# A change to a kernel

A Trainium2 kernel in Tile. Each change is traced through the code before it is run; then its result is given, and at the end why.

## The inputs

From the reference program:

~~~python
D_MODEL = 1024
BATCH = 1
SEQ = 2048
DEPTH = 1
GRID_W = 64
CTX_LEN = 256
RMS_EPS = 1e-6
N_BRANCH = 3
F_WIDTH = D_MODEL // 4
F_GROUPS = 4
F_GROUP_DIM = F_WIDTH // F_GROUPS
S5_WIDTH = D_MODEL // 4
S5_GROUP_DIM = 16
S5_GROUPS = S5_WIDTH // S5_GROUP_DIM
S5_STATE = 64
S5_DT_MIN = 1e-3
S5_DT_MAX = 1e-1
NA_WIDTH = D_MODEL // 2
NA_HEAD_DIM = 64
NA_HEADS = NA_WIDTH // NA_HEAD_DIM
NA_KH = 8
NA_KW = 16
D_FF = 4 * D_MODEL
OFF_S5 = F_WIDTH
OFF_Q = OFF_S5 + S5_WIDTH
OFF_K = OFF_Q + NA_WIDTH
OFF_V = OFF_K + NA_WIDTH
OFF_G = OFF_V + NA_WIDTH
IN_WIDTH = OFF_G + N_BRANCH * D_MODEL
kernel_name = "hybrid_fnet_s5_natten_diffusion_block"
~~~

The reference program's inputs, by name, type and shape:

~~~text
x: float32 [1, 2048, 1024]
c: float32 [1, 1024]
ctx: float32 [1, 256, 1024]
c_ctx: float32 [1024]
w_mod: float32 [1, 1024, 6144]
b_mod: float32 [1, 6144]
g_norm1: float32 [1, 1024]
g_norm2: float32 [1, 1024]
w_in: float32 [1, 1024, 5120]
w_br_a: float32 [1, 256, 1024]
w_br_b: float32 [1, 256, 1024]
w_br_c: float32 [1, 512, 1024]
w_out: float32 [1, 1024, 1024]
s5_lam_re: float32 [1, 2, 16, 64]
s5_lam_im: float32 [1, 2, 16, 64]
s5_log_dt: float32 [1, 2, 16]
s5_b_re: float32 [1, 2, 16, 64, 16]
s5_b_im: float32 [1, 2, 16, 64, 16]
s5_c_re: float32 [1, 2, 16, 16, 64]
s5_c_im: float32 [1, 2, 16, 16, 64]
s5_d: float32 [1, 16, 16]
s5_w_glu: float32 [1, 256, 256]
na_rpb: float32 [1, 8, 15, 31]
w_ff1: float32 [1, 1024, 4096]
w_ff2: float32 [1, 4096, 1024]
g_final: float32 [1024]
~~~

## The kernel

This version passes the check below. Parts that the changes do not touch are left out, as marked.

~~~python
import math
from contextlib import ExitStack
import numpy as np
import concourse.bass as bass
import concourse.tile as tile
from concourse import mybir
from concourse._compat import with_exitstack
from concourse.masks import make_identity
F32 = mybir.dt.float32
F32R = mybir.dt.float32r
I32 = mybir.dt.int32
AF = mybir.ActivationFunctionType
OP = mybir.AluOpType
AX = mybir.AxisListType
PSUM = bass.MemoryType.PSUM
DRAM = bass.MemoryType.DRAM
P = 128
D = 1024
KT = D // P
S = 2048
CTX = 256
HALF = 1024
NB = 512
FF = 4096
# ... lines 25 to 32 left out
def constants():
# ... lines 34 to 54 left out
    for g in range(2):
        s = slice(g * 64, g * 64 + 64)
# ... lines 57 to 79 left out
def f32(t):
    return t.bitcast(F32)
@with_exitstack
def block_kernel(ctx: ExitStack, tc: tile.TileContext, I, out, C, stages=None, taps=None):
# ... lines 84 to 86 left out
    pool = lambda name, bufs=1, **kw: tc.tile_pool(name=name, bufs=bufs, **kw)
    dram = ctx.enter_context(pool("dram", space=DRAM))
    ps = ctx.enter_context(pool("ps", space=PSUM))
    const = ctx.enter_context(pool("const"))
    def psum(tag, shape=(P, NB), dt=F32):
        return ps.tile(list(shape), dt, name="ps_" + tag, tag=tag, bufs=PSB[tag])
    ud = dram.tile([256, 8, 320], F32, name="ud")
    zd = dram.tile([P, 16, 256], F32, name="zd")
    qd = dram.tile([8, P, S], F32, name="qd")
    kd = dram.tile([512, S + CTX], F32, name="kd")
    vd = dram.tile([8, P, 18, 64], F32, name="vd")
    hxd = dram.tile([KT, 2, P, HALF], F32, name="hxd")
    gd = dram.tile([3 * D, S], F32, name="gd")
    fad = dram.tile([256, S], F32, name="fad")
    sbd = dram.tile([256, 8, 256], F32, name="sbd")
    ncd = dram.tile([512, S], F32, name="ncd")
    rsd = dram.tile([8, S], F32, name="rsd")
    rid = dram.tile([8, S], F32, name="rid")
    kkd = dram.tile([2, 16, 16, 8, 16], F32, name="kkd")
    s5g = dram.tile([256, 8, 256], F32, name="s5g")
    rpd = dram.tile([120, 64, P], F32, name="rpd")
    gtd = dram.tile([2, D], F32, name="gtd")
    lmd = dram.tile([P, 512], F32, name="lmd")
    ld = dram.tile([8, P, 2, 256], F32, name="ld")
# ... lines 111 to 116 stand in the diff
    make_identity(nc, ident)
    ones = const.tile([P, P], F32, name="ones")
    nc.gpsimd.memset(ones, 1.0)
    half_neg = const.tile([P, 16], F32, name="half_neg")
    nc.gpsimd.memset(half_neg, -0.5)
    with tc.high_priority():
        vrow = const.tile([80, P], F32, name="vrow")
        nc.sync.dma_start(vrow[0:8], I["c"].rearrange("o (k p) -> (o k) p", p=P))
        nc.sync.dma_start(vrow[8:16], I["c_ctx"].rearrange("(k p) -> k p", p=P))
        nc.scalar.dma_start(vrow[16:24], I["g_norm1"].rearrange("o (k p) -> (o k) p", p=P))
        nc.scalar.dma_start(vrow[24:32], I["g_norm2"].rearrange("o (k p) -> (o k) p", p=P))
        nc.scalar.dma_start(vrow[32:80], I["b_mod"].rearrange("o (k p) -> (o k) p", p=P))
        pt = psum("t")
        nc.tensor.transpose(pt[:, 0:80], vrow, ident[0:80, 0:80])
        vcol = const.tile([P, 80], F32, name="vcol")
        nc.vector.tensor_copy(vcol, pt[:, 0:80])
        th = const.tile([P, 16], F32, name="th")
        nc.scalar.activation(th, vcol[:, 0:16], AF.Tanh, scale=0.5)
        nc.vector.scalar_tensor_tensor(th, th, 1.0, vcol[:, 0:16], op0=OP.add, op1=OP.mult)
        scol = const.tile([P, KT, 2], F32, name="scol")
        nc.vector.tensor_scalar(scol.rearrange("p k s -> p s k"), th.rearrange("p (s k) -> p s k", s=2),
                                0.5, None, op0=OP.mult)
    g1c = vcol[:, 16:24]
    g2c = vcol[:, 24:32]
    def splitw(raw, hi, lo, hi_eng="act", lo_eng="dve"):
        if hi_eng == "act":
            nc.scalar.activation(hi, raw, AF.Copy)
        else:
# ... lines 145 to 154 stand in the diff
        nc.scalar.activation(junk, xt, AF.Square, accum_out=st[:, 0:1])
        nc.vector.tensor_scalar(st[:, 1:2], st[:, 0:1], 1.0 / n, 1e-6, op0=OP.mult, op1=OP.add)
        nc.gpsimd.tensor_tensor(st[:, 2:3], st[:, 1:2], half_neg[:, 0:1], op=OP.pow)
        return st[:, 2:3]
    def norm_group(sb, tiles, which, hx, c0):
        n = len(tiles) * P
        for k in range(KT):
            pt = psum("t")
            for i, t in enumerate(tiles):
                nc.tensor.transpose(pt[:, i * P:(i + 1) * P], t[:, k * P:(k + 1) * P], ident)
            tmp = sb.tile([P, NB], F32, name="tmpT", bufs=3)
            sc, sh = (t[k][:, which:which + 1] for t in (acol, bcol))
            if k % 2:
                nc.scalar.activation(tmp[:, :n], pt[:, :n], AF.Identity, scale=sc, bias=sh)
            else:
                nc.vector.tensor_scalar(tmp[:, :n], pt[:, :n], sc, sh, op0=OP.mult, op1=OP.add)
            hi, lo = (t[:, c0:c0 + n] for t in hx[k])
            nc.scalar.activation(hi, tmp[:, :n], AF.Copy)
            nc.vector.tensor_tensor(lo, tmp[:, :n], f32(hi), op=OP.subtract)
    wst = ctx.enter_context(ExitStack())
    wp = wst.enter_context(pool("wp"))
    ev = wst.enter_context(pool("ev"))
    loads = []
    def wunit(cols, lo_eng="dve"):
        raw = wp.tile([P, KT, P], F32, name="wraw", bufs=2)
        loads.append(nc.sync.dma_start(raw, cols.rearrange("(k p) c -> p k c", p=P)).ins)
        hi = wp.tile([P, KT, P], F32R, name="whi", bufs=2)
        lo = wp.tile([P, KT, P], F32R, name="wlo", bufs=2)
        splitw(raw, hi, lo, lo_eng=lo_eng)
        return hi, lo
    acol = [const.tile([P, 2], F32, name=f"acol{c}") for c in range(KT)]
    bcol = [const.tile([P, 2], F32, name=f"bcol{c}") for c in range(KT)]
    a2 = const.tile([P, KT], F32, name="a2")
    b2 = const.tile([P, KT], F32, name="b2")
    dcol = const.tile([P, 16], F32, name="dcol")
    on_dve = (2,5)
    def modulation(m1, c):
        wm = m1.tile([P, KT, 2, P], F32, name="wm", bufs=6)
        for s in range(2):
            lm = nc.sync.dma_start(wm[:, :, s], I["w_mod"][0, :, s * D + c * P:s * D + (c + 1) * P].rearrange(
                "(k p) n -> p k n", p=P))
        pt = psum("t")
        if c in on_dve:
            acc = m1.tile([P, 2, 256], F32, name="macc", bufs=2)
            for w in range(2):
                for k in range(KT):
# ... lines 201 to 205 left out
        else:
            po = psum("g")
            for k in range(KT):
                nc.tensor.matmul(po[0:2, 0:256], scol[:, k], wm[:, k].rearrange("p s n -> p (s n)"),
                                 start=k == 0, stop=k == KT - 1)
            row = m1.tile([2, 256], F32, name="mrow", bufs=2)
            nc.scalar.activation(row, po[0:2, 0:256], AF.Copy)
        for s, dst in ((0, bcol[c]), (1, acol[c])):
# ... lines 214 to 217 left out
            else:
                nc.tensor.transpose(pt[:, s * 2:s * 2 + 2], row[:, s * P:(s + 1) * P], ident[0:2, 0:2])
# ... lines 220 to 222 left out
    def hx_tiles(pl, w, nm):
        return [tuple(pl.tile([P, w], F32R, name=f"{nm}{e}{k}") for e in "hl") for k in range(KT)]
# ... lines 225 to 227 left out
    def reload():
        hx = hx_tiles(hxp, HALF, "hx")
        for k in range(KT):
# ... lines 231 to 233 left out
    def products(wh, wl, blocks, kouter):
        def one(pt, blk, k):
            c0, w, hx, tok = blk
            h, l = hx[k]
            mm3(pt[:, :w], wh[:, k], wl[:, k], h[:, c0:c0 + w], l[:, c0:c0 + w], k == 0, k == KT - 1)
        if kouter:
            pts = [psum("g") for _ in blocks]
            for k in range(KT):
                for pt, blk in zip(pts, blocks):
                    one(pt, blk, k)
            for pt, blk in zip(pts, blocks):
                yield pt, blk[1], blk[3]
        else:
            for blk in blocks:
                pt = psum("g")
                for k in range(KT):
                    one(pt, blk, k)
                yield pt, blk[1], blk[3]
    def of_half(hx, half):
        return [(b * NB, NB, hx, half * HALF + b * NB) for b in range(2)]
    def a_unit(kind, n, blocks, lo_eng="dve", kouter=False):
        off = {"f": 0, "u": 256, "q": 512, "k": 1024, "v": 1536}[kind] + n * P
        wh, wl = wunit(w_in[:, off:off + P], lo_eng)
        for pt, w, tok in products(wh, wl, blocks, kouter):
            o = pt[:, :w]
            if kind == "u":
                nch = w // 8
                t = ev.tile([P, 8, 64], F32, name="ev", bufs=3)
                nc.scalar.activation(t[:, :, :nch], o.rearrange("p (c t) -> p t c", t=8), AF.Copy)
# ... lines 263 to 265 left out
            elif kind == "k":
                t = ev.tile([P, NB], F32, name="ev", bufs=3)
                nc.scalar.activation(t[:, :w], o, AF.Copy)
                nc.scalar.dma_start(kd[n * P:(n + 1) * P, tok:tok + w], t[:, :w])
            elif kind == "q":
                qh = ev.tile([P, NB], F32R, name="ev", bufs=3)
                ql = ev.tile([P, NB], F32R, name="ev", bufs=3)
                nc.scalar.activation(qh, o, AF.Copy, scale=0.125)
                nc.vector.scalar_tensor_tensor(ql, o, 0.125, f32(qh), op0=OP.mult, op1=OP.subtract)
                for hh2 in range(2):
                    s = slice(hh2 * 64, hh2 * 64 + 64)
                    nc.scalar.dma_start(qd[2 * n + hh2, 0:64, tok:tok + w], f32(qh)[s])
                    nc.scalar.dma_start(qd[2 * n + hh2, 64:128, tok:tok + w], f32(ql)[s])
            else:
                t = ev.tile([P, NB], F32, name="ev", bufs=3)
                nc.scalar.activation(t[:, :w], o, AF.Copy)
                p2 = psum("o")
                for i in range(w // P):
                    nc.tensor.transpose(p2[:, i * P:(i + 1) * P], t[:, i * P:(i + 1) * P], ident)
                t2 = ev.tile([P, NB], F32, name="ev", bufs=3)
                nc.scalar.activation(t2[:, :w], p2[:, :w], AF.Copy)
                if kind == "f":
                    for i in range(w // P):
                        a = tok // P + i
                        nc.scalar.dma_start(
                            zd[a * 8:(a + 1) * 8, :, n * P:(n + 1) * P].rearrange("i j c -> j i c"),
                            t2[:, i * P:(i + 1) * P])
                else:
                    for hh2 in range(2):
                        nc.scalar.dma_start(
                            vd[2 * n + hh2, :, tok // P:(tok + w) // P, :],
                            t2[:, :w].rearrange("p (a h c) -> p h a c", h=2, c=64)[:, hh2])
    def gate(n, hx, half, kouter=False):
        wh, wl = wunit(w_in[:, 2048 + n * P:2048 + (n + 1) * P])
        for pt, w, tok in products(wh, wl, of_half(hx, half), kouter):
            t = ev.tile([P, NB], F32, name="ev", bufs=3)
            nc.scalar.activation(t, pt, AF.Tanh, scale=0.5)
            nc.scalar.dma_start(gd[n * P:(n + 1) * P, tok:tok + NB], t)
    with pool("pa", side="right") as pa:
        hx0 = hx_tiles(pa, HALF, "hxa")
        hc = hx_tiles(pa, CTX, "hc")
        def load(px, src, row0, nt, bufs=4):
            tiles = []
            for i in range(nt):
                xt = px.tile([P, D], F32, name="xt", bufs=bufs)
                nc.sync.dma_start(xt, src[0, row0 + i * P:row0 + (i + 1) * P, :])
                r = rms_tile(px, xt, D)
                nc.vector.tensor_scalar(xt, xt, r, None, op0=OP.mult)
                tiles.append(xt)
            return tiles
        with tc.high_priority(), pool("m1") as m1, pool("px", side="right") as px:
            for c in range(KT):
                lm = modulation(m1, c)
                if c == 4:
                    with tc.issue_after(lm):
                        t0 = load(px, I["x"], 0, 4, 8)
            with tc.issue_after(lm):
                t1 = load(px, I["x"], 512, 4, 8)
            norm_group(px, t0, 0, hx0, 0)
            norm_group(px, t1, 0, hx0, 512)
            norm_group(px, load(px, I["ctx"], 0, 2, 8), 1, hc, 0)
# ... lines 327 to 336 left out
        for _ in prep5:
# ... lines 338 to 340 left out
        hx1 = hx_tiles(hxp, HALF, "hx")
        with pool("px", side="right") as px:
            for c0 in (0, 512):
                norm_group(px, load(px, I["x"], HALF + c0, 4), 0, hx1, c0)
        m2s = ExitStack()
        m2 = m2s.enter_context(pool("m2"))
        for part in range(8):
            base = 2048 + part * NB
            acc = m2.tile([P, NB], F32, name="acc", bufs=1)
            for k in range(KT):
                wm = m2.tile([P, NB], F32, name="wm2", bufs=3)
                nc.sync.dma_start(wm, I["w_mod"][0, k * P:(k + 1) * P, base:base + NB])
# ... lines 353 to 356 left out
            if part in (0, 1, 6, 7):
                row = m2.tile([1, NB], F32, name="row", bufs=1)
                nc.sync.dma_start(row, I["b_mod"][:, base:base + NB])
                pt = psum("t")
# ... lines 361 to 363 left out
            else:
                pt = psum("t")
                for k in range(4):
                    nc.tensor.matmul(pt[:, k:k + 1], acc[:, k * P:(k + 1) * P], ones[:, 0:1], start=True, stop=True)
                h = slice(part % 2 * 4, part % 2 * 4 + 4)
                bm = vcol[:, 32 + base // P:36 + base // P]
                if part < 4:
                    nc.vector.tensor_tensor(b2[:, h], pt[:, 0:4], bm, op=OP.add)
# ... lines 372 to 376 left out
        pt = psum("t")
# ... lines 378 to 384 left out
        pt = psum("t")
# ... lines 386 to 409 left out
    with pool("gl", side="right") as gl:
        wr = gl.tile([P, 2, 256], F32, name="wgr")
        nc.sync.dma_start(wr, I["s5_w_glu"][0].rearrange("(k p) n -> p k n", p=P))
        wh = gl.tile([P, 2, 256], F32R, name="wgh")
        wl = gl.tile([P, 2, 256], F32R, name="wgl")
        splitw(wr, wh, wl)
        for b in range(4):
            t = slice(2 * b, 2 * b + 2)
            G = gl.tile([P, 2, 2, 256], F32, name="G", bufs=2)
# ... lines 419 to 446 left out
    for _ in m:
        pass
    if taps is not None:
        taps(dict(scratch, a2=a2, b2=b2, gtd=gtd))
def fourier(g, ft):
    nc, psum, mm3, C = g.nc, g.psum, g.mm3, g.C
    zd, fad, ident = g.zd, g.fad, g.ident
# ... lines 454 to 460 left out
    for ch in range(2):
        A = ft.tile([P, 2, 10, P], F32, name="ftA")
        for jj in range(8):
# ... lines 464 to 468 left out
            wh = ft.tile([P, 2, 256], F32R, name="fwh", bufs=2)
            wl = ft.tile([P, 2, 256], F32R, name="fwl", bufs=2)
# ... lines 471 to 482 left out
        def turn(n):
# ... lines 484 to 588 left out
    v.tensor_tensor(cs, c0, a, op=OP.mult)
    v.tensor_tensor(b, s0, m1, op=OP.mult)
    v.tensor_tensor(cs, cs, b, op=OP.subtract)
    v.tensor_tensor(cs, cs, sg, op=OP.mult)
def cmul(v, tmp, ore, oim, ar, ai, br, bi):
    v.tensor_tensor(ore, ar, br, op=OP.mult)
    v.tensor_tensor(tmp, ai, bi, op=OP.mult)
    v.tensor_tensor(ore, ore, tmp, op=OP.subtract)
    v.tensor_tensor(oim, ar, bi, op=OP.mult)
    v.tensor_tensor(tmp, ai, br, op=OP.mult)
    v.tensor_tensor(oim, oim, tmp, op=OP.add)
def cmul_neg(v, tmp, ore, oim, ar, ai, br, nbi):
    v.tensor_tensor(ore, ar, br, op=OP.mult)
    v.tensor_tensor(tmp, ai, nbi, op=OP.mult)
    v.tensor_tensor(ore, ore, tmp, op=OP.add)
    v.tensor_tensor(oim, ar, nbi, op=OP.mult)
    v.tensor_tensor(tmp, ai, br, op=OP.mult)
    v.tensor_tensor(oim, oim, tmp, op=OP.subtract)
def s5_prep(g):
    nc, tc, pool, psum, I = g.nc, g.tc, g.pool, g.psum, g.I
    ident, kkd, lmd, ld, cd, dcol = g.ident, g.kkd, g.lmd, g.ld, g.cd, g.dcol
    v = nc.vector
    with pool("s5") as sp:
# ... lines 612 to 615 left out
        with pool("s5p") as pp:
# ... lines 617 to 631 left out
            xr = pp.tile([P, 16], F32, name="xr")
# ... lines 633 to 638 left out
            cs = pp.tile([P, 16], F32, name="cs")
# ... lines 640 to 643 left out
            t0 = pp.tile([P, 16], F32, name="t0")
            t1 = pp.tile([P, 16], F32, name="t1")
# ... lines 646 to 702 left out
        with pool("s5x") as sx:
# ... lines 704 to 713 left out
            for d in range(2):
                X = sx.tile([P, 2, 8, 8, 16], F32, name="X", bufs=2)
# ... lines 716 to 738 left out
            for d in range(2):
                X = Xs[d]
# ... lines 741 to 752 left out
                for a in range(0, 8, 2):
# ... lines 754 to 758 left out
                    L = sx.tile([P, 2, 2, 2, 64], F32, name="L", bufs=2)
# ... lines 760 to 765 left out
def s5(g):
    nc, tc, pool, psum, mm3, I = g.nc, g.tc, g.pool, g.psum, g.mm3, g.I
    ud, sbd, s5g, lmd, ld, kmd, cd = g.ud, g.sbd, g.s5g, g.lmd, g.ld, g.kmd, g.cd
    ident, kkd, dcol = g.ident, g.kkd, g.dcol
    v = nc.vector
    NC5 = 288
    with pool("s5", side="right") as sp:
# ... lines 773 to 786 left out
        with pool("s5x", side="right") as sx, pool("s5k", side="right") as sk:
            U = load_u(sx, 0, 8)
            for a in range(8):
                Uh, Ul = split_u(sx, U, a)
                L = sx.tile([P, 2, 2, P], F32, name="L", bufs=2)
# ... lines 792 to 820 left out
        with pool("ft", side="right") as ft:
            fourier(g, ft)
            with pool("s5c", side="right") as sc:
                for d in range(2):
# ... lines 825 to 830 left out
                    st = -1 if d == 0 else 1
# ... lines 832 to 867 left out
        with pool("s5r", side="right") as sr:
            for aa in range(4):
                gt = sr.tile([P, 2, 2, 256], F32, name="gt", bufs=2)
                U = load_u(sr, 2 * aa, 2)
                for a2 in range(2):
                    a = aa * 2 + a2
                    Uh, Ul = split_u(sr, U, a2)
# ... lines 875 to 878 left out
                    g.splitw(CT, Ch, Cl)
# ... lines 880 to 883 left out
                    g.splitw(KM, kmh, kml)
                    HT = sr.tile([P, 2, 2, 256], F32, name="HT", bufs=2)
                    for h in range(2):
                        hs = slice(h * 64, h * 64 + 64)
                        for d in range(2):
                            w = slice(31, 287) if d == 0 else slice(1, 257)
                            for c in range(2):
                                src = Sx[hs, c, d * 8 + a, w]
                                if c == 0:
                                    v.tensor_copy(HT[0:64, d, h], src)
                                else:
                                    nc.scalar.activation(HT[64:128, d, h], src, AF.Copy)
                    Hh = sr.tile([P, 2, 2, 256], F32R, name="Hh", bufs=2)
                    Hl = sr.tile([P, 2, 2, 256], F32R, name="Hl", bufs=2)
                    g.splitw(HT, Hh, Hl)
                    pt = psum("s")
                    for h in range(2):
                        o = pt[:, h * 256:(h + 1) * 256]
                        mm3(o, kmh[:, h], kml[:, h], Uh[:, h, 32:288], Ul[:, h, 32:288], True, False)
                        for d in range(2):
                            mm3(o, Ch[:, d, h], Cl[:, d, h], Hh[:, d, h], Hl[:, d, h], False, d == 1)
                    w = sr.tile([P, NB], F32, name="gw", bufs=2)
                    nc.scalar.activation(w, pt, AF.Square)
                    v.tensor_scalar(w, w, 0.044715, 1.0, op0=OP.mult, op1=OP.add)
                    v.tensor_tensor(w, pt, w, op=OP.mult)
                    nc.scalar.activation(w, w, AF.Tanh, scale=math.sqrt(2.0 / math.pi))
                    v.scalar_tensor_tensor(gt[:, a2].rearrange("p h c -> p (h c)"), w, 1.0, pt,
                                           op0=OP.add, op1=OP.mult)
                for t in range(8):
                    nc.scalar.dma_start(
                        s5g[aa * 64:(aa + 1) * 64, t, :].rearrange("(a n) c -> n a c", n=16),
                        gt[t * 16:(t + 1) * 16].rearrange("p a h c -> p (a h) c"))
def attention(g):
    nc, tc, pool, psum, mm3, I, C = g.nc, g.tc, g.pool, g.psum, g.mm3, g.I, g.C
    ident, qd, kd, vd, ncd, rsd, rid, rpd = g.ident, g.qd, g.kd, g.vd, g.ncd, g.rsd, g.rid, g.rpd
    v = nc.vector
    w_in = g.w_in
    LAG, NST = 12, 18
    with pool("at", side="right") as at:
# ... lines 923 to 926 left out
        def table(h):
            bt = at.tile([P, 23, 64], F32, name="bt", bufs=2)
            for j in range(2):
                t1 = at.tile([P, 7, 64], F32, name="t1", tag="kraw", bufs=2)
                for e in range(2):
                    nc.sync.dma_start(t1[e * 64:(e + 1) * 64],
                                      bap(rpd, (h * 15 + 1 - e + 7 * j) * 64 * P + 63, [[P - 1, 64], [64 * P, 7], [1, 64]]))
                v.tensor_tensor(bt[:, 7 * j:7 * j + 7], t1, cmask[:, None, :].to_broadcast([P, 7, 64]), op=OP.add)
# ... lines 935 to 938 left out
        def chunk(h, c):
            n = 512 if c < 4 else CTX
            raw = at.tile([P, NB], F32, name="kraw", bufs=2)
            for e in range(2):
                nc.sync.dma_start(raw[e * 64:(e + 1) * 64, :n], kd[h * 64:(h + 1) * 64, c * 512:c * 512 + n])
            nt = n // P
            sfx, bufs = ("", 4) if c < 4 else ("x", 2)
            kk = at.tile([P, n], F32R, name="kk" + sfx, bufs=bufs)
            nc.scalar.activation(kk, raw[:, :n], AF.Copy)
            nc.gpsimd.tensor_tensor(kk[64:128], raw[64:128, :n], f32(kk)[64:128], op=OP.subtract)
            vr = at.tile([P, 4, 64], F32, name="vr", bufs=2)
            nc.sync.dma_start(vr[:, :nt], vd[h, :, 4 * c:4 * c + nt, :])
            vh = at.tile([P, nt, 65], F32R, name="vh" + sfx, bufs=bufs)
            vl = at.tile([P, nt, 64], F32R, name="vl" + sfx, bufs=bufs)
            nc.gpsimd.memset(f32(vh)[:, :, 64:65], 1.0)
            nc.scalar.activation(vh[:, :, 0:64], vr[:, :nt], AF.Copy)
            nc.gpsimd.tensor_tensor(vl, vr[:, :nt], f32(vh)[:, :, 0:64], op=OP.subtract)
            return kk, vh, vl
        def rows_of(a, q):
            rr = []
            for r in range(8 * q, 8 * q + 8):
                rs = min(max(r - 4, 0), 24)
                if rs <= 2 * a + 1 and rs + 8 > 2 * a:
                    rr.append(r)
            return rr
        def scores(h, q, bt, ck, X):
# ... lines 965 to 969 left out
            for a in [16] + list(range(16)) + [17]:
                if a >= 16:
                    pieces.append((a, 0, NB, 0, NB, None))
                    continue
                rr = rows_of(a, q)
                if rr:
# ... lines 976 to 979 left out
                    pieces.append((a, c0, c1, p0, p1, rr))
            M = at.tile([P, NB], F32, name="mx", bufs=2)
            tiles = []
            for (a, c0, c1, p0, p1, rr) in [pieces[0], pieces[-1]] + pieces[1:-1]:
                kk, vh, vl = ck(a // 4)
                j = a % 4
                pt = psum("s")
                o = pt[:, p0:p1]
                for i in range(2):
                    nc.tensor.matmul(o, kk[:, j * P:(j + 1) * P], qs[:, i, p0:p1], start=i == 0, stop=i == 1)
                st = at.tile([P, NB], F32, name="st", bufs=NST)
                if rr is None:
                    nc.scalar.activation(st, pt, AF.Copy)
                else:
                    segs = []
                    for r in rr:
# ... lines 996 to 1000 left out
                        else:
                            segs.append([r, 1, ed, b])
                    for r, n, ed, b in segs:
                        s = slice((r - 8 * q) * 64, (r - 8 * q + n) * 64)
                        v.tensor_tensor(st[:, s], pt[:, s], bt[:, b:b + n].rearrange("p a b -> p (a b)"), op=OP.add)
                if a == 16:
                    s0 = st
                elif a == 17:
                    v.tensor_tensor(M, s0, st, op=OP.max)
                else:
                    v.tensor_tensor(M[:, c0:c1], M[:, c0:c1], st[:, c0:c1], op=OP.max)
                tiles.append((a, c0, c1, p0, p1, st, vh, vl, j))
                yield
            pt = psum("t")
            for i in range(4):
                nc.tensor.transpose(pt[:, i * P:(i + 1) * P], M[:, i * P:(i + 1) * P], ident)
            mc = at.tile([P, 4], F32, name="mc", bufs=2)
            v.tensor_reduce(mc, pt.rearrange("p (a b) -> p a b", a=4), axis=AX.X, op=OP.max)
            mb = psum("t")
            for i in range(4):
                nc.tensor.transpose(mb[:, i * P:(i + 1) * P], mc[:, i:i + 1].to_broadcast([P, P]), ident)
            X["mb"], X["tiles"] = mb, [tiles[0]] + tiles[2:] + [tiles[1]]
        def values(h, q, X):
            mb, tiles = X["mb"], X["tiles"]
            po = psum("o")
            late = []
            for n, (a, c0, c1, p0, p1, st, vh, vl, j) in enumerate(tiles):
                v.tensor_tensor(st[:, c0:c1], st[:, c0:c1], mb[:, c0:c1], op=OP.subtract)
                nc.scalar.activation(st[:, c0:c1], st[:, c0:c1], AF.Exp)
# ... lines 1030 to 1035 left out
                nc.scalar.activation(ph[:, c0:c1], st[:, c0:c1], AF.Copy)
                e = nc.gpsimd if n < len(tiles) - 1 else v
                e.tensor_tensor(pl[:, c0:c1], st[:, c0:c1], f32(ph)[:, c0:c1], op=OP.subtract)
                late.append((po[0:65, p0:p1], vh[:, j], pl[:, p0:p1]))
                nc.tensor.matmul(po[0:65, p0:p1], vh[:, j], ph[:, p0:p1], start=n == 0, stop=False)
                last = nc.tensor.matmul(po[0:64, p0:p1], vl[:, j], ph[:, p0:p1], start=False, stop=False)
                if n >= 1:
                    o, l, r = late.pop(0)
                    last = nc.tensor.matmul(o, l, r, start=False, stop=False)
                yield last
            o, l, r = late.pop(0)
            nc.tensor.matmul(o, l, r, start=False, stop=True)
            ot = at.tile([P, NB], F32, name="ot", bufs=1)
            nc.scalar.activation(ot[0:65], po[0:65], AF.Copy)
            nc.scalar.dma_start(ncd[h * 64:(h + 1) * 64, q * NB:(q + 1) * NB], ot[0:64])
            nc.scalar.dma_start(rsd[h:h + 1, q * NB:(q + 1) * NB], ot[64:65])
        def all_scores():
# ... lines 1053 to 1055 left out
            for h in range(8):
# ... lines 1057 to 1061 left out
                for q in range(4):
                    if q == 3:
                        ck(3)
                        nxt = begin(h + 1) if h < 7 else None
                    X = {}
                    made.append((h, q, X))
                    yield from scores(h, q, bt, ck, X)
        def all_values():
            while made:
                h, q, X = made.pop(0)
                yield from values(h, q, X)
                if q == 3:
                    r = at.tile([P, 16], F32, name="rs", bufs=2)
                    nc.sync.dma_start(r, rsd[h].rearrange("(p n) -> p n", n=16))
                    v.reciprocal(r, r)
                    nc.sync.dma_start(rid[h].rearrange("(p n) -> p n", n=16), r)
        made = []
        sgen, vgen = all_scores(), all_values()
        for _ in range(LAG):
            next(sgen)
        while True:
            a = next(sgen, 0)
            b = next(vgen, 0)
            if a == 0 and b == 0:
                break
def merge_mlp(g):
# ... lines 1088 to 1094 stand in the diff
        return (ml if tag in ("A2", "B1", "B2") else mr).tile(list(shape), dt, name="pg" + tag, tag=tag,
                                                                  bufs=BUFS[tag])
    def small(shape=(P, NB), dt=F32):
        return page("T", shape, dt)
    def rms(xt):
        junk = mr.tile([P, D], mybir.dt.bfloat16, name="junk")
        st = mr.tile([P, 4], F32, name="st", bufs=8)
        nc.scalar.activation(junk, xt, AF.Square, accum_out=st[:, 0:1])
        v.tensor_scalar(st[:, 1:2], st[:, 0:1], 1.0 / D, 1e-6, op0=OP.mult, op1=OP.add)
        nc.gpsimd.tensor_tensor(st[:, 2:3], st[:, 1:2], g.half_neg[:, 0:1], op=OP.pow)
        return st[:, 2:3]
    def branches(t0, b, br):
        tok = t0 + b * NB
        for k in range(KT):
            raw = small()
            p = page("A2" if b else "A1")
            r = slice((k % 2) * P, (k % 2 + 1) * P)
            if k in (2, 3):
                nc.sync.dma_start(raw.rearrange("p (t c) -> p t c", t=8), sbd[r, :, tok // 8:tok // 8 + 64])
                nc.scalar.activation(p[:, 0], raw, AF.Copy, scale=0.25)
                v.scalar_tensor_tensor(p[:, 1], raw, 0.25, f32(p)[:, 0], op0=OP.mult, op1=OP.subtract)
            else:
                if k < 2:
                    nc.sync.dma_start(raw, fad[r, tok:tok + NB])
                else:
                    nc.sync.dma_start(raw, ncd[(k - 4) * P:(k - 3) * P, tok:tok + NB])
                    rb = small()
                    for e in range(2):
                        nc.sync.dma_start(rb[e * 64:(e + 1) * 64],
                                          bap(rid, (2 * (k - 4) + e) * S + tok, [[0, 64], [1, NB]]))
                    v.tensor_tensor(raw, raw, rb, op=OP.mult)
                g.splitw(raw, p[:, 0], p[:, 1])
            br[b, k] = p
    def merged(t0, br):
        parts = ((0, 2, "w_br_a"), (2, 4, "w_br_b"), (4, 8, "w_br_c"))
        mp, got = {}, {}
        for d, b in [(0, 0), (1, 0), (0, 1), (1, 1)] + [(d, b) for d in range(2, KT) for b in range(2)]:
            if d not in got:
                raw = page("R", (P, KT, P), F32)
                for k0, k1, nm in parts:
                    nc.sync.dma_start(raw[:, k0:k1], I[nm][0, :, d * P:(d + 1) * P].rearrange("(k p) c -> p k c", p=P))
                wh = page("W", (P, KT, P))
                wl = page("W", (P, KT, P))
                g.splitw(raw, wh, wl)
                gts = []
                for i in range(3):
                    t = page("X", (P, HALF), F32)
                    nc.sync.dma_start(t, gd[i * D + d * P:i * D + (d + 1) * P, t0:t0 + HALF])
                    gts.append(t)
                got[d] = wh, wl, gts
            wh, wl, gts = got[d]
            acc = None
            for i, (k0, k1, _) in enumerate(parts):
                gt = gts[i][:, b * NB:(b + 1) * NB]
                pt = psum("gst"[i])
                for k in range(k0, k1):
                    mm3(pt, wh[:, k], wl[:, k], br[b, k][:, 0], br[b, k][:, 1], k == k0, k == k1 - 1)
                if i == 1:
                    o = gt.rearrange("p (c t) -> p c t", t=8)
                    v.scalar_tensor_tensor(o, o, 1.0, pt.rearrange("p (t c) -> p c t", t=8), op0=OP.add, op1=OP.mult)
                else:
                    v.scalar_tensor_tensor(gt, gt, 1.0, pt, op0=OP.add, op1=OP.mult)
                if acc is not None:
                    nc.gpsimd.tensor_tensor(acc, acc, gt, op=OP.add)
                else:
                    acc = gt
            p = page("B1" if d < 4 else "B2")
            nc.scalar.activation(p[:, 0], acc, AF.Copy, scale=0.5)
            v.scalar_tensor_tensor(p[:, 1], acc, 0.5, f32(p)[:, 0], op0=OP.mult, op1=OP.subtract)
# ... lines 1164 to 1170 stand in the diff
            nc.sync.dma_start(g1, bap(gtd, n * NB, [[0, P], [1, NB]]))
            wo = []
            for kk in range(KT // 2):
                raw = page("R", dt=F32)
                nc.sync.dma_start(raw, I["w_out"][0, kk * 256:(kk + 1) * 256, cs].rearrange("(k p) c -> p k c", p=P))
                v.tensor_tensor(raw, raw, g1[:, None, :].to_broadcast([P, 2, NB]), op=OP.mult)
                for i in range(2):
                    p = page("A2" if n else "A1")
                    g.splitw(raw[:, i], p[:, 0], p[:, 1])
                    wo.append(p)
            for a in range(8):
                if n == 0:
                    xt = page("X", (P, D), F32)
                    nc.sync.dma_start(xt, I["x"][0, t0 + a * P:t0 + (a + 1) * P, :])
                    x2.append(xt)
                pt = psum("gs"[a % 2])
                ts = slice((a % 4) * P, (a % 4 + 1) * P)
                for k in range(KT):
                    m = mp[a // 4, k]
                    mm3(pt, m[:, 0, ts], m[:, 1, ts], wo[k][:, 0], wo[k][:, 1], k == 0, k == KT - 1)
                v.tensor_tensor(x2[a][:, cs], pt, x2[a][:, cs], op=OP.add)
                if n == 1 and a % 4 == 3:
                    b = a // 4
                    tiles = []
                    for aa in range(4 * b, 4 * b + 4):
# ... lines 1196 to 1263 stand in the diff
    ml = g.ctx.enter_context(pool("ml"))
    gt2 = ml.tile([P, D], F32, name="gt2")
    nc.sync.dma_start(gt2, bap(gtd, D, [[0, P], [1, D]]))
    branches(HALF, 1, br)
    def ahead():
        for b in range(2):
# ... lines 1270 to 1277 stand in the diff
def kernel(**inputs):
    import concourse.bacc as bacc
    from concourse.bass_utils import run_bass_kernel_spmd
    nc = bacc.Bacc("TRN2", target_bir_lowering=False, num_devices=1)
    arrays, I, C = {}, {}, {}
    for name in _INS:
        a = np.ascontiguousarray(inputs[name])
        arrays[f"in_{name}_dram"] = a
        I[name] = nc.dram_tensor(f"in_{name}_dram", a.shape, mybir.dt.from_np(a.dtype), kind="ExternalInput").ap()
    for name, a in constants().items():
        arrays[f"const_{name}_dram"] = a
        C[name] = nc.dram_tensor(f"const_{name}_dram", a.shape, F32, kind="ExternalInput").ap()
    out = nc.dram_tensor("out_0_dram", (1, S, D), F32, kind="ExternalOutput").ap()
    with tile.TileContext(nc, schedule_with_timeline_sim=True) as tc:
        block_kernel(tc, I, out, C)
    r = run_bass_kernel_spmd(nc, [arrays], core_ids=[0])
    return r.results[0]["out_0_dram"]
~~~

## The check

Each version is built for the chip and then run in the instruction-level simulator with its race detector on. The run must end, and the outputs must be finite and agree with the reference within bounds. A version can fail by a data race, a semaphore race, a deadlock, NaN or inf, wrong values, a read of memory that it has not written, or a refusal by the build. The simulator fills memory that was never written with NaN and refuses most reads of bytes that still belong to an earlier tile. Tile gives a tile its slot at its first write; tiles of one tag take their slots in the order in which the code first writes them, while other ready work may be reordered; a deadlock over slots is found when the kernel is built.

## Change 1, to the kernel above

~~~diff
--- before.py
+++ after.py
@@ -111,6 +111,8 @@
     w1d = dram.tile([2, P, 16, 256], F32, name="w1d")
     kmd = dram.tile([8, P, 256], F32, name="kmd")
     cd = dram.tile([8, P, 2, 2, P], F32, name="cd")
+    x2d = dram.tile([2, KT, P, D], F32, name="x2d")
+    hcd = [dram.tile([7, 16, P, NB], F32, name=f"hcd{t}") for t in range(2)]
     scratch = dict(ud=ud, zd=zd, qd=qd, kd=kd, vd=vd, gd=gd, fad=fad, sbd=sbd, ncd=ncd, rid=rid)
     w_in = I["w_in"][0]
     ident = const.tile([P, P], F32, name="ident")
@@ -145,10 +147,10 @@
             nc.vector.tensor_copy(hi, raw)
         e = nc.vector if lo_eng == "dve" else nc.gpsimd
         e.tensor_tensor(lo, raw, f32(hi), op=OP.subtract)
-    def mm3(out_, lh, ll, rh, rl, first, last):
-        nc.tensor.matmul(out_, lh, rh, start=first, stop=False)
-        nc.tensor.matmul(out_, lh, rl, start=False, stop=False)
-        nc.tensor.matmul(out_, ll, rh, start=False, stop=last)
+    def mm3(out_, lh, ll, rh, rl, first, last, more=False):
+        nc.tensor.matmul(out_, lh, rh, start=first, stop=False, skip_group_check=more)
+        nc.tensor.matmul(out_, lh, rl, start=False, stop=False, skip_group_check=more)
+        nc.tensor.matmul(out_, ll, rh, start=False, stop=last, skip_group_check=more)
     def rms_tile(sb, xt, n):
         junk = sb.tile([P, D], mybir.dt.bfloat16, name="junk", bufs=1)
         st = sb.tile([P, 4], F32, name="st", bufs=4)
@@ -1088,7 +1090,6 @@
     nc, tc, pool, psum, mm3, I = g.nc, g.tc, g.pool, g.psum, g.mm3, g.I
     ident, gd, fad, sbd, ncd, rid, out, gtd = g.ident, g.gd, g.fad, g.sbd, g.ncd, g.rid, g.out, g.gtd
     v = nc.vector
-    G = 2
     BUFS = dict(A1=8, A2=8, B1=8, B2=8, X=8, W=4, R=2, T=7)
     mr = g.ctx.enter_context(pool("mr", side="right"))
     def page(tag, shape=(P, 2, NB), dt=F32R):
@@ -1164,7 +1165,12 @@
             mp[b, d] = p
         return mp
     def projected(t0, mp):
-        x2, h2 = [], {}
+        x2, TW, blk = [], {}, {}
+        def factor(j, k, src, tag):
+            p = page(tag)
+            nc.scalar.activation(p[:, 0], src, AF.Copy)
+            v.tensor_tensor(p[:, 1], src, f32(p)[:, 0], op=OP.subtract)
+            TW[j, k] = p
         for n in range(2):
             cs = slice(n * NB, (n + 1) * NB)
             g1 = small()
@@ -1196,68 +1202,190 @@
                         r = rms(x2[aa])
                         xn = page("B1", (P, D), F32)
                         v.tensor_scalar(xn, x2[aa], r, None, op0=OP.mult)
+                        nc.scalar.dma_start(g.x2d[t0 // HALF, aa], x2[aa])
                         tiles.append(xn)
-                    for k in range(KT):
-                        pt = psum("t")
-                        for i, t in enumerate(tiles):
-                            nc.tensor.transpose(pt[:, i * P:(i + 1) * P], t[:, k * P:(k + 1) * P], ident)
-                        tmp = small()
-                        nc.scalar.activation(tmp, pt, AF.Identity, scale=g.a2[:, k:k + 1], bias=g.b2[:, k:k + 1])
-                        p = page("A2" if b else "A1")
-                        v.tensor_copy(p[:, 0], tmp)
-                        v.tensor_tensor(p[:, 1], tmp, f32(p)[:, 0], op=OP.subtract)
-                        h2[b, k] = p
-        return x2, h2
-    def mlp(t0, x2, h2, ahead):
-        for f0 in range(0, FF // P, G):
-            hid, w2s = [], []
-            for f in range(f0, f0 + G):
-                raw = page("R", (P, KT, P), F32)
-                nc.sync.dma_start(raw, I["w_ff1"][0, :, f * P:(f + 1) * P].rearrange("(k p) c -> p k c", p=P))
-                wh = page("W", (P, KT, P))
-                wl = page("W", (P, KT, P))
-                g.splitw(raw, wh, wl)
-                hb = []
-                for b in range(2):
-                    pt = psum("g")
-                    for k in range(KT):
-                        mm3(pt, wh[:, k], wl[:, k], h2[b, k][:, 0], h2[b, k][:, 1], k == 0, k == KT - 1)
-                    r = small()
-                    nc.scalar.activation(r, pt, AF.Relu)
-                    nc.scalar.activation(r, r, AF.Square)
-                    p = page("B1")
-                    g.splitw(r, p[:, 0], p[:, 1])
-                    hb.append(p)
-                hid.append(hb)
-                raw = page("R", (P, D), F32)
-                nc.sync.dma_start(raw, I["w_ff2"][0, f * P:(f + 1) * P, :])
-                v.tensor_tensor(raw, raw, gt2, op=OP.mult)
-                vh = page("B2", (P, D))
-                vl = page("B2", (P, D))
-                g.splitw(raw, vh, vl)
-                w2s.append((vh, vl))
-            last = f0 + G == FF // P
+                    for kk in range(4):
+                        blk[b, kk] = page("B2", dt=F32)
+                        for i, k in enumerate((kk, kk + 4)):
+                            pt = psum("t")
+                            for q, t in enumerate(tiles):
+                                nc.tensor.transpose(pt[:, q * P:(q + 1) * P], t[:, k * P:(k + 1) * P], ident)
+                            nc.scalar.activation(blk[b, kk][:, i], pt, AF.Identity, scale=g.a2[:, k:k + 1],
+                                                 bias=g.b2[:, k:k + 1])
+                        if b == 0:
+                            factor(0, kk, blk[0, kk][:, 0], "A1")
+                            factor(1, kk, blk[0, kk][:, 1], "A1")
+                        else:
+                            t1, t2 = small(), small()
+                            nc.gpsimd.tensor_tensor(t1, blk[1, kk][:, 0], blk[0, kk][:, 0], op=OP.subtract)
+                            v.tensor_tensor(t2, blk[1, kk][:, 1], t1, op=OP.subtract)
+                            factor(2, kk, t2, "A2")
+                            factor(3, kk, t1, "A2")
+                            nc.gpsimd.tensor_tensor(t1, blk[1, kk][:, 1], blk[1, kk][:, 0], op=OP.subtract)
+                            nc.gpsimd.tensor_tensor(t2, blk[0, kk][:, 1], t2, op=OP.subtract)
+                            factor(4, kk, t1, "B1")
+                            factor(5, kk, blk[1, kk][:, 1], "B1")
+                            factor(6, kk, t2, "B2")
+        return TW
+    ORDER = (0, 1, 2, 3, 4, 5, 6)
+    CHAIN = ((0, True), (1, True), (0, False), (2, True), (0, False), (2, False), (0, False))
+    def hidden(t0, TW):
+        hcd = g.hcd[t0 // HALF]
+        def prepare(q):
+            raw = []
+            for kh in range(2):
+                r = page("X", (P, 4, 2, P), F32)
+                nc.sync.dma_start(r.rearrange("p k f c -> p k (f c)"),
+                                  I["w_ff1"][0, kh * 512:(kh + 1) * 512, q * 256:(q + 1) * 256].rearrange(
+                                      "(k p) c -> p k c", p=P))
+                raw.append(r)
+            a11, a21, a12, a22 = (raw[kh][:, :, f] for kh in range(2) for f in range(2))
+            s12, s34 = (page("B2", (P, 2, 4, P), F32) for _ in range(2))
+            v.tensor_tensor(s12[:, 0], a21, a22, op=OP.add)
+            v.tensor_tensor(s12[:, 1], s12[:, 0], a11, op=OP.subtract)
+            v.tensor_tensor(s34[:, 0], a11, a21, op=OP.subtract)
+            v.tensor_tensor(s34[:, 1], a12, s12[:, 1], op=OP.subtract)
+            return a11, a12, s12[:, 1], s12[:, 0], s34[:, 0], s34[:, 1], a22
+        def finish(q, j, pt, c):
+            if j in (0, 2, 3):
+                c[j] = small()
+                nc.scalar.activation(c[j], pt, AF.Copy)
+                return
+            if j == 6:
+                o = small()
+                nc.scalar.activation(o, pt, AF.Relu)
+            else:
+                o = c.pop({1: 0, 4: 3, 5: 2}[j])
+                v.tensor_tensor(o, o, pt, op=OP.add)
+                nc.scalar.activation(o, o, AF.Relu)
+            nc.scalar.activation(o, o, AF.Square)
+            p = nc.gpsimd
+            if j == 1:
+                c["11"] = o
+                nc.scalar.dma_start(hcd[0, q], o)
+            elif j == 4:
+                c["22"] = o
+                nc.scalar.dma_start(hcd[6, q], o)
+            elif j == 5:
+                s12, s34 = (page("R", dt=F32) for _ in range(2))
+                p.tensor_tensor(s12[:, 1], o, c["22"], op=OP.add)
+                p.tensor_tensor(s12[:, 0], s12[:, 1], c["11"], op=OP.subtract)
+                p.tensor_tensor(s34[:, 0], c["11"], o, op=OP.subtract)
+                nc.scalar.dma_start(hcd[2:4, q].rearrange("j p n -> p j n"), s12)
+                c["s"] = s12, s34
+            else:
+                s12, s34 = c["s"]
+                nc.scalar.dma_start(hcd[1, q], o)
+                p.tensor_tensor(s34[:, 1], o, s12[:, 0], op=OP.subtract)
+                nc.scalar.dma_start(hcd[4:6, q].rearrange("j p n -> p j n"), s34)
+        steps = [(q, j) for q in range(2) for j in range(2)] + [(q, j) for q in range(2) for j in range(2, 7)]
+        steps += [(q, j) for q in range(2, 16) for j in range(7)]
+        srcs, bank, cs = {}, {}, {}
+        for q, j in steps:
+            if j == 0:
+                srcs[q], bank[q], cs[q] = prepare(q), {}, {}
+            b, new = CHAIN[j]
+            p = page("W", (P, 2, 4, P))
+            nc.scalar.activation(p[:, 0], srcs[q][j], AF.Copy)
+            v.tensor_tensor(p[:, 1], srcs[q][j], f32(p)[:, 0], op=OP.subtract)
+            if new:
+                bank[q][b] = psum("sgt"[b])
+            pt = bank[q][b]
+            for k in range(4):
+                t = TW[j, k]
+                mm3(pt, p[:, 0, k], p[:, 1, k], t[:, 0], t[:, 1], new and k == 0, k == 3, not new)
+            finish(q, j, pt, cs[q])
+    def mlp(t0, ahead):
+        hcd = g.hcd[t0 // HALF]
+        y = [page("X", (P, D), F32) for _ in range(8)]
+        turn = [0]
+        def banks():
+            turn[0] ^= 1
+            return [psum(c) for c in ("ggtt", "ssso")[turn[0]]]
+        halves = [slice(n * NB, (n + 1) * NB) for n in range(2)]
+        def split(src, tag):
+            out = []
+            for s in src:
+                h, l = page(tag), page(tag)
+                nc.scalar.activation(h, s, AF.Copy)
+                v.tensor_tensor(l, s, f32(h), op=OP.subtract)
+                out.append((h, l))
+            return out
+        for q in range(4):
+            w = {}
+            for kk, n in ((0, 0), (1, 0), (0, 1), (1, 1)):
+                w[kk, n] = []
+                for h in range(2):
+                    r = page("A1", dt=F32)
+                    f0 = (8 * q + 4 * h) * P
+                    nc.sync.dma_start(r, I["w_ff2"][0, f0:f0 + 4 * P, halves[n]].rearrange(
+                        "(a k p) c -> k p a c", k=2, p=P)[kk])
+                    w[kk, n].append(r)
+            src = {0: w[0, 0], 1: w[1, 0]}
+            last = q == 3
             if last:
-                gf = page("B1", (P, D), F32)
+                gf = page("R", (P, D), F32)
                 nc.sync.dma_start(gf, bap(I["g_final"], 0, [[0, P], [1, D]]))
-                ahead()
-            for a in range(8):
-                ts = slice((a % 4) * P, (a % 4 + 1) * P)
-                for n in range(2):
-                    cs = slice(n * NB, (n + 1) * NB)
-                    pt = psum("st"[n])
-                    for i in range(G):
-                        hp = hid[i][a // 4]
-                        mm3(pt, hp[:, 0, ts], hp[:, 1, ts], w2s[i][0][:, cs], w2s[i][1][:, cs], i == 0, i == G - 1)
-                    v.tensor_tensor(x2[a][:, cs], pt, x2[a][:, cs], op=OP.add)
-                if last:
-                    r = rms(x2[a])
-                    if t0 and a < 4:
-                        nc.scalar.activation(x2[a], x2[a], AF.Copy, scale=r)
-                        nc.gpsimd.tensor_tensor(x2[a], x2[a], gf, op=OP.mult)
+            bank = {}
+            for j in range(7):
+                hs = []
+                for h in range(2):
+                    r = page("B2", dt=F32)
+                    nc.sync.dma_start(r, hcd[ORDER[j], 4 * q + 2 * h:4 * q + 2 * h + 2].rearrange("a p n -> p a n"))
+                    hs.append(r)
+                if j == 2:
+                    t1 = [page("W", dt=F32) for _ in range(2)]
+                    t2 = [page("W", dt=F32) for _ in range(2)]
+                    for h in range(2):
+                        v.tensor_tensor(t1[h], w[0, 1][h], w[0, 0][h], op=OP.subtract)
+                        v.tensor_tensor(t2[h], w[1, 1][h], t1[h], op=OP.subtract)
+                    src[2], src[3] = t2, t1
+                if j == 4:
+                    for h in range(2):
+                        nc.gpsimd.tensor_tensor(w[0, 1][h], w[1, 1][h], w[0, 1][h], op=OP.subtract)
+                    src[4], src[5] = w[0, 1], w[1, 1]
+                    for h in range(2):
+                        nc.gpsimd.tensor_tensor(w[1, 0][h], w[1, 0][h], t2[h], op=OP.subtract)
+                    src[6] = w[1, 0]
+                L = split(hs, "B1")
+                R = split(src[j], "A2")
+                if last and j == 6:
+                    ahead()
+                b, new = CHAIN[j]
+                if new:
+                    bank[b] = banks()
+                rb, cn = ((0, 0), (0, 0), (0, 1), (1, 1), (1, 1), (0, 1), (1, 0))[j]
+                def product(i, k):
+                    h, z = k // 2, k % 2
+                    ts = slice(i * P, (i + 1) * P)
+                    mm3(bank[b][i], L[h][0][:, z, ts], L[h][1][:, z, ts], R[h][0][:, z], R[h][1][:, z],
+                        new and k == 0, k == 3, not new)
+                def evict(i):
+                    o = y[4 * rb + i][:, halves[cn]]
+                    if q == 0 and j in (0, 2, 3, 6):
+                        nc.scalar.activation(o, bank[b][i], AF.Copy)
                     else:
-                        v.scalar_tensor_tensor(x2[a], x2[a], r, gf, op0=OP.mult, op1=OP.mult)
-                    nc.scalar.dma_start(out[0, t0 + a * P:t0 + (a + 1) * P, :], x2[a])
+                        v.tensor_tensor(o, bank[b][i], o, op=OP.add)
+                if last and j == 6:
+                    for i in range(4):
+                        for k in range(4):
+                            product(i, k)
+                        evict(i)
+                else:
+                    for k in range(4):
+                        for i in range(4):
+                            product(i, k)
+                    for i in range(4):
+                        evict(i)
+                if last and j >= 5:
+                    for a in range(4 * (j - 5), 4 * (j - 4)):
+                        xr = page("B2", (P, D), F32)
+                        nc.sync.dma_start(xr, g.x2d[t0 // HALF, a])
+                        v.tensor_tensor(y[a], y[a], gt2, op=OP.mult)
+                        v.tensor_tensor(y[a], y[a], xr, op=OP.add)
+                        r = rms(y[a])
+                        v.scalar_tensor_tensor(y[a], y[a], r, gf, op0=OP.mult, op1=OP.mult)
+                        nc.scalar.dma_start(out[0, t0 + a * P:t0 + (a + 1) * P, :], y[a])
     br = {}
     branches(HALF, 0, br)
     yield
@@ -1270,8 +1398,8 @@
             branches(0, b, br)
     for t0, f in ((HALF, ahead), (0, lambda: None)):
         mp = merged(t0, br)
-        x2, h2 = projected(t0, mp)
-        mlp(t0, x2, h2, f)
+        hidden(t0, projected(t0, mp))
+        mlp(t0, f)
 _INS = ["x", "c", "ctx", "c_ctx", "w_mod", "b_mod", "g_norm1", "g_norm2", "w_in", "w_br_a", "w_br_b", "w_br_c",
         "w_out", "s5_lam_re", "s5_lam_im", "s5_log_dt", "s5_b_re", "s5_b_im", "s5_c_re", "s5_c_im", "s5_d",
         "s5_w_glu", "na_rpb", "w_ff1", "w_ff2", "g_final"]
~~~

### Trace

1. Hunks, in order.
- `x2d`, `hcd`: new DRAM tiles.
- `mm3`: gains `more`, passed as `skip_group_check`.
- `G = 2` is removed.
- `projected`: `TW`, `blk` and `factor` replace `h2`, on tags A1, A2, B1, B2 and T, with a store to `g.x2d`.
- `hidden` is new: tags X, B2, W, R, T; PSUM tags s, g, t; stores to `hcd`.
- `mlp` is rewritten: y on X, weights on A1, halves on B2, splits on B1 and A2, differences on W, PSUM `"ggtt"` and `"ssso"`.
- The driver loop calls `hidden(t0, projected(t0, mp))`, then `mlp(t0, f)`.

2. DRAM names. `g.x2d[t0 // HALF, aa]` has shape (P, D) and matches `x2[aa]`. `hcd` is a list of two tiles, indexed by `t0 // HALF`. How `g` is filled stands in left-out lines, so whether it carries the new names cannot be shown here. `x2d` is written per aa 0..7 in `projected` and read per a 0..7 in `mlp`.

3. `projected`, b = 0 (n = 1, a = 3). B1 has 8 slots, holding `mp[b, 0..3]`; the four of b = 0 have had their last use, so four `xn` fit. B2 likewise holds `mp[b, 4..7]`; four `blk[0, kk]` take the freed slots. A1 held `wo` of n = 0, last used at n = 0, a = 7, so its eight slots serve `TW[0,*]` and `TW[1,*]`.

4. `projected`, b = 1 (a = 7). Four `xn` take B1; four slots remain. kk = 0 and kk = 1 write TW4 and TW5, filling them. At kk = 2 the write of `TW[4, 2]` needs a slot, and `xn` is freed only after the transposes of kk = 3. Does this close a cycle? Those transposes need PSUM t, and their evictions need `blk[1, 3]` on B2. B2 order is `blk[1,2]`, `TW[6,2]`, `blk[1,3]`. `TW[6,2]` reads t2, which does not depend on TW4 or TW5. At that time B2 holds `blk[0,3]`, `blk[1,2]`, TW6 of kk 0, 1, 2: five of eight. So `blk[1,3]` gets a slot, the transposes run as ready work, and `xn` frees four slots. No cycle by itself, given that ready work may be reordered.

5. Algebra of `projected`. t1 = B12-B11, t2 = B22-t1, later t1 = B22-B12, t2 = B21-t2. These are T1, T2, T3 and minus T4 of the seven-product form. Each overwrite of t1 or t2 follows its `factor` read in program order, and Tile tracks the write after read.

6. `prepare(q)`. `raw[kh][:, :, f]` is (P, 4, P), and the order kh, f gives a11, a21, a12, a22. The returned list is a11, a12, S2, S1, S3, S4, a22, paired with B11, B21, T2, T1, T3, B22, -T4. That matches. X pages are 4·2·128·4 = 4096 bytes, as before. B2 holds four TW6 plus two pages per q; steps prepare q = 0 and q = 1 together, four pages, total eight. q = 2 follows q = 0's last use at j = 5. Fits.

7. `hidden` PSUM. CHAIN gives bank 0 at j 0, 2, 4, 6, bank 1 at j 1, bank 2 at j 3, 5, on tags s, g, t: one tile of each per q, so the three live groups sit on separate tags. Does continuing after `stop` lose the sum? The Trainium skill's PSUM page says `last_mm` has no observable effect and that the bits stay until the next `first_mm` over that bank; only j = 0 starts it. The sum continues. The ACT copy at j = 0 reads before j = 2 writes, an order Tile keeps.

8. `finish`. j1: P1+P2 = C11. j4: P5+U3 = C22. j5: U2+(P5+P3) = C12. j6: C21. Slots of `hcd`: 0 is C11, 1 is C21, 2:4 are S2 and S1, 4:6 are S3 and S4, 6 is C22. For the transposed left factor these are in j order. T live at once: about five in the interleaved first two q, against seven. R takes two pages per q. GpSimd operands `o`, `c` and `s12` are SBUF tiles, as its lack of a PSUM port demands.

9. `mlp` operands. `"(a k p) c -> k p a c"` picks the even or odd block of f, matching `hcd`'s halves. w fills A1 with eight pages. L takes four B1 pages per j and R four A2 pages per j, two generations each.

10. `mlp` PSUM, q = 0. `turn` starts at 0, and `banks()` flips it first.
- j = 0: `CHAIN[0] = (0, True)`, turn 1, so bank[0] = s, s, s, o.
- j = 1: `(1, True)`, turn 0, so bank[1] = g, g, t, t.
- j = 2: `(0, False)` continues bank[0].
- j = 3: `(2, True)`, turn 1, so bank[2] = s, s, s, o.
- j = 4: `(0, False)` uses bank[0] again, j = 5 bank[2], j = 6 bank[0].
Can bank[0] and bank[2] live together? Both are full (P, NB) F32 tiles, 2 KiB, one bank each. Together they ask for six s and two o, all eight banks, while g and t also need banks in the same pool. PSB is left out, but no values of it within eight banks supply this.

11. Could reordering rescue it by finishing bank[0] first? bank[0] is free only after the products and evict of j = 6. The j = 6 matmuls overwrite what the evict of j = 4 reads, `v.tensor_tensor(o, bank[b][i], o, op=OP.add)`, so they follow that evict. The j = 4 evict has (rb, cn) = (1, 1), the same y half that the j = 3 evict writes by `AF.Copy`, so it follows j = 3's evict. That needs the j = 3 matmuls, whose first write needs a slot of s or o held by bank[0]. The cycle is slot of bank[2] → j = 6 on bank[0] → j = 4 evict → j = 3 evict → bank[2] written. It has no way out.

12. Does a partial supply help, say a fourth s? Each i has its own chain, and at least one tile of bank[2] still finds no slot; o would need two. The later q repeat it, with the tags swapped from one q to the next: q = 1 starts on g, g, t, t, and bank[2] asks for g, g, t, t again.

13. Remaining places. The output tail multiplies by `gt2`, adds `xr`, normalises and stores; y is complete for rows 0..3 after j = 5 and rows 4..7 after j = 6. `ahead()` at the last j = 6 allocates A pages after `split(src[6])`, behind the cycle. No closer fault was found before it.

14. Weighing. The algebra and the SBUF slots hold on the printed lines. The slot cycle in `mlp` at q = 0, j = 3 is certain on every schedule and is met when the kernel is scheduled, before any value is computed. The forecast is a deadlock over PSUM slots, found at build.

Verdict before the run: it deadlocks (chance of passing: 4 in 100).

### Result

The version deadlocked.

~~~text
DeadlockException: Deadlock detected!
Tile pgR_21828 (needed by I-21829, InstDMACopy from kernel.py::1136) is waiting for a slot of tag 'R' of pool 'mr' (bufs=2); all of that tag's slots are held by pgR_21049, pgR_21779.
Tile ps_s_19669 (needed by I-19673, InstMatmult from kernel.py::151) is waiting for a slot of tag 's' of pool 'ps' (bufs=3); all of that tag's slots are held by ps_s_19437, ps_s_19438, ps_s_19439.
Tile ps_o_19672 (needed by I-19682, InstMatmult from kernel.py::151) is waiting for a slot of tag 'o' of pool 'ps' (bufs=1); all of that tag's slots are held by ps_o_19440.
Tile pgT_21612 (needed by I-21613, InstDMACopy from kernel.py::1124) is waiting for a slot of tag 'T' of pool 'mr' (bufs=7); all of that tag's slots are held by pgT_21571, pgT_21576, pgT_21581, pgT_21586, pgT_21591, pgT_21600, pgT_21609.
Tile pgB1_19877 (needed by I-19879, InstActivation from kernel.py::1310) is waiting for a slot of tag 'B1' of pool 'ml' (bufs=8); all of that tag's slots are held by pgB1_19653, pgB1_19654, pgB1_19657, pgB1_19658, pgB1_19805, pgB1_19806, pgB1_19809, pgB1_19810.
Tile pgA2_19885 (needed by I-19887, InstActivation from kernel.py::1310) is waiting for a slot of tag 'A2' of pool 'ml' (bufs=8); all of that tag's slots are held by pgA2_19661, pgA2_19662, pgA2_19665, pgA2_19666, pgA2_19813, pgA2_19814, pgA2_19817, pgA2_19818.
Tile pgB2_20193 (needed by I-20194, InstDMACopy from kernel.py::1334) is waiting for a slot of tag 'B2' of pool 'ml' (bufs=8); all of that tag's slots are held by pgB2_19873, pgB2_19875, pgB2_19961, pgB2_19963, pgB2_20037, pgB2_20039, pgB2_20113, pgB2_20115.
Tile pgA1_19957 (needed by I-19958, InstDMACopy from kernel.py::1321) is waiting for a slot of tag 'A1' of pool 'mr' (bufs=8); all of that tag's slots are held by pgA1_19405, pgA1_19407, pgA1_19945, pgA1_19947, pgA1_19949, pgA1_19951, pgA1_19953, pgA1_19955.
If the tiles on a line above must be live at the same time, raise bufs= for their tag or give some of them another tag.
[cut]
~~~

## Trying a fix

Steps 10 and 11 found it: ps_s_19669 and ps_o_19672 open `bank[2]` at j = 3, while ps_s_19437 to 19439 and ps_o_19440 are the live `bank[0]`. `turn[0] ^= 1` must flip for `bank[1]` only. The remaining printed waits follow; the message is cut.

~~~diff
--- before.py
+++ after.py
@@ -1300,6 +1300,7 @@
         y = [page("X", (P, D), F32) for _ in range(8)]
         turn = [0]
-        def banks():
-            turn[0] ^= 1
+        def banks(b):
+            if b == 1:
+                turn[0] ^= 1
             return [psum(c) for c in ("ggtt", "ssso")[turn[0]]]
         halves = [slice(n * NB, (n + 1) * NB) for n in range(2)]
@@ -1354,5 +1355,5 @@
                 b, new = CHAIN[j]
                 if new:
-                    bank[b] = banks()
+                    bank[b] = banks(b)
                 rb, cn = ((0, 0), (0, 0), (0, 1), (1, 1), (1, 1), (0, 1), (1, 0))[j]
                 def product(i, k):
~~~

At q = 0, `bank[0]` takes g, g, t, t and both later banks take s, s, s, o, the second after the evict of j = 1. The next q opens on the set that j = 5 frees, so no bank waits on a later one. Slot counts stay. The remaining risk is `ahead()`, whose A2 pages wait for the j = 6 products; those need nothing from it. Numerical bounds are also untested, but passing is likely. Chance of passing: 82 in 100.

The patched version passed the check.

The patched version passed, though it was not run on a chip. It cures the fault: the second set now serves `bank[1]` and then `bank[2]`, and every sum and pairing of the change stays. It gives up nothing that the failing version could have run. The first try's "must flip for `bank[1]` only" is too strong: flipping for `bank[0]` and `bank[1]`, but not for `bank[2]`, would also keep `bank[2]` off `bank[0]`'s set.

## Why change 1 failed

The message shows the waits: a tile waits while all slots of its tag are held. A slot is freed only after its holder's last use. Before the change, each `pt = psum("st"[n])` in `mlp` was summed over `G` and added into `x2` at once, so no group had to stay open while a later one was opened. `CHAIN` ended that, and the toggle put `bank[2]` on the tags of the still open `bank[0]`.

On a chip. The build stops while the instructions are being ordered, so no program exists and nothing reaches a chip.

The trace in hindsight. Step 10 decided it by unrolling `turn`; step 11 closed the cycle through the j = 3 and j = 4 evicts of one y half. Step 2 left open how `g` is filled, and step 10 left `PSB` open. The message settles s = 3 and o = 1. The pass of the patched version shows that step 4's B1 squeeze in `projected` resolves, with those lines unchanged, and that no second fault lay behind the cycle for this check.

To carry over. When accumulators outlive the step that opened them and share PSUM tags by a toggle, unroll the toggle against each one's last use, and check that all those that must be live at the same time never need more slots of a tag than it has.
